# A change to a kernel

A Trainium2 kernel in raw Bass. Each change is traced through the code before it is run; then its result is given, and at the end why.

## The inputs

From the reference program:

~~~python
D_MODEL = 1024
BATCH = 1
SEQ = 256
DEPTH = 2
GRID_W = 64
CTX_LEN = 256
CHUNK = 64
GLA_HEADS = 4
GLA_DK = 64
GLA_DV = 128
GLA_GATE_RANK = 16
GLA_GATE_TAU = 16.0
ATT_Q_HEADS = 8
ATT_KV_HEADS = 2
ATT_HEAD_DIM = 64
ATT_GROUP = ATT_Q_HEADS // ATT_KV_HEADS
ROPE_AXIS_DIM = ATT_HEAD_DIM // 2
ROPE_THETA = 10000.0
Q_BLOCK = 128
HGRN_HEADS = 8
HGRN_DF = 128
HGRN_DV = D_MODEL // HGRN_HEADS
D_FF = ((8 * D_MODEL + 3 * 256 - 1) // (3 * 256)) * 256
EVEN_SIZES = (GLA_HEADS * GLA_DK, GLA_HEADS * GLA_DK, GLA_HEADS * GLA_DV, GLA_HEADS * GLA_DV, 2 * GLA_GATE_RANK,
              ATT_Q_HEADS * ATT_HEAD_DIM, ATT_KV_HEADS * ATT_HEAD_DIM, ATT_KV_HEADS * ATT_HEAD_DIM)
ODD_SIZES = (HGRN_HEADS * HGRN_DF,) * 3 + (HGRN_HEADS * HGRN_DV,) * 2
EVEN_MIX = GLA_HEADS * GLA_DV + ATT_Q_HEADS * ATT_HEAD_DIM
ODD_MIX = HGRN_HEADS * HGRN_DV
N_EVEN = (DEPTH + 1) // 2
N_ODD = DEPTH // 2
EPS = 1e-6
ADA_CHUNKS = 6
H_A = 8
Q_LORA = 256
KV_LORA = 128
NOPE_DIM = 64
def setup_inputs(seed=0):
    out = dict(first_inputs(seed))
    for name, value in second_inputs(seed + 1).items():
        if name != "x":
            out[name + "_2"] = value
    return out
def setup_inputs(seed=0):
    import zlib
    import numpy as np
    out = dict(_drawn_inputs(seed))
    spreads = {}
    factors = {'norm_post_mix': 3.748,
     'norm_pre_ffn': 3.39,
     'norm_post_ffn': 4.23,
     'gla_b_gate': 8.0,
     'gla_out_norm': 5.585,
     'att_q_norm': 8.0,
     'att_k_norm': 8.0,
     'hgrn_lower_bounds': 8.0,
     'hgrn_out_norm': 6.597,
     'norm1_g_2': 8.0,
     'norm2_g_2': 6.705,
     'mla_q_norm_g_2': 8.0,
     'mla_w_uq_2': 4.082,
     'mla_kv_norm_g_2': 8.0,
     'mla_qn_g_2': 8.0,
     'mla_kn_g_2': 8.0,
     's5_a_re_f_2': 64.0,
     's5_a_im_f_2': 59.496,
     's5_b_re_f_2': 64.0,
     's5_b_im_f_2': 64.0,
     's5_c_re_f_2': 64.0,
     's5_c_im_f_2': 64.0,
     's5_log_dt_f_2': 64.0,
     's5_a_re_b_2': 64.0,
     's5_a_im_b_2': 59.832,
     's5_b_re_b_2': 64.0,
     's5_b_im_b_2': 64.0,
     's5_c_re_b_2': 64.0,
     's5_c_im_b_2': 64.0,
     's5_log_dt_b_2': 64.0}
    for name, (base, spread) in spreads.items():
        noise = np.random.default_rng([zlib.crc32(name.encode()), seed]).standard_normal(out[name].shape)
        drawn = base * np.exp(spread * noise) if base else spread * noise
        out[name] = jnp.asarray(drawn.astype(out[name].dtype))
    for name, factor in factors.items():
        out[name] = (out[name] * factor).astype(out[name].dtype)
    return out
~~~

## The kernel

This version passes the check below. Parts that the changes do not touch are left out, as marked.

~~~python
from contextlib import ExitStack
import itertools
import math
import numpy as np
import concourse.bass as bass
from concourse import mybir
F32 = mybir.dt.float32
F32R = mybir.dt.float32r
U8 = mybir.dt.uint8
ALU = mybir.AluOpType
ACT = mybir.ActivationFunctionType
AX = mybir.AxisListType
D = 1024
KT = 8
T = 512
# ... lines 16 to 19 left out
LEVELS = (64, 32, 16, 8, 4, 2, 1)
VEC = {}
def _vec_layout():
    at = 0
# ... lines 24 to 38 left out
def _cst_layout():
    at = 0
# ... lines 41 to 47 left out
    early, at = at, stay
# ... lines 49 to 59 left out
    def then_inc(self, sem, step):
        return self
BLANK = Blank()
class Events:
    def __init__(self, nc, ctx):
        self.nc, self.ctx = nc, ctx
        self.sems, self.n, self.at, self.bank, self.ends = {}, {}, {}, {}, {}
        self.counting = True
# ... lines 68 to 79 left out
class Engine:
    def __init__(self, p, name, e, core=None, stage="start"):
        self.p, self.E, self.name, self.e, self.stage = p, p.E, name, e, stage
        self.core = {"seen": {}, "table": None, "turn": {}, "free": {}, "frees": {}} if core is None else core
        self.kind = stage.split(".")[-1]
        self.own = None
    def on(self, stage):
        return type(self)(self.p, self.name, self.e, self.core, stage)
    def sig(self, *key, bank=None):
        name = f"{self.kind}_{self.name}"
        n = self.E.up(name, (self.stage,) + key if key else None, 1)
        self.own = (name, n)
        if self.E.counting:
            self.E.ends[self.stage, self.name] = (name, n)
        if bank is not None:
            self.E.bank[(self.stage,) + key] = bank
        return self.E.sem(name), 1
    def wait_ge(self, *key, of=None):
        key = (of or self.stage,) + key if key else None
        if key is None:
            if self.own is not None:
                self._wait(*self.own)
            return None
        if key in self.E.at or not self.E.counting:
            self._wait(*self.E.at[key])
        return self.p.ps[self.E.bank[key]] if key in self.E.bank else None
# ... lines 106 to 111 left out
        for (stage, _), (name, n) in list(self.E.ends.items()):
# ... lines 113 to 117 left out
class Pe(Engine):
    def mm(self, out, w, x, start, stop):
        if self.e is None:
            return BLANK
        return self.e.matmul(out, w, x, start=start, stop=stop, skip_group_check=True)
    def mm3(self, out, w, x, start, stop):
        for n, (i, j) in enumerate(((0, 1), (0, 0), (1, 0))):
            ins = self.mm(out, w[i], x[j], start and n == 0, stop and n == 2)
        return ins
# ... lines 127 to 130 left out
    def take(self, lo=0, hi=8):
        i = lo + self.core["turn"].get((lo, hi), 0) % (hi - lo)
        self.core["turn"][lo, hi] = self.core["turn"].get((lo, hi), 0) + 1
        self.vacant(i)
        return i, self.p.ps[i]
    def vacant(self, i):
        if i in self.core["free"]:
            stage, key = self.core["free"][i]
            self.wait_ge(*key, of=stage)
    def until(self, i, *key):
        self.core["free"][i] = (self.stage, key)
class Vec(Engine):
# ... lines 143 to 155 left out
        return BLANK if self.e is None else self.e.scalar_tensor_tensor(out=out, in0=a, scalar=s, in1=b, op0=op0, op1=op1)
    def copy(self, out, a):
        return BLANK if self.e is None else self.e.tensor_copy(out, a)
# ... lines 159 to 168 left out
class Act(Engine):
    def act(self, out, a, func, scale=1.0, bias=0.0, accum=None):
        t = TABLES.get(func)
        if t and t != self.core["table"]:
            self.core["table"] = t
            if self.e is not None:
                self.e.preload_act_table_set(t)
        if self.e is None:
            return BLANK
        if accum is None:
            return self.e.activation(out, a, func, bias=bias, scale=scale)
        return self.e.activation(out, a, func, bias=bias, scale=scale, accum_out=accum)
    def copy(self, out, a, scale=None):
        if self.e is None:
            return BLANK
        return self.e.activation(out, a, ACT.Copy) if scale is None else self.e.activation(out, a, ACT.Copy, scale=scale)
class Sp(Engine):
    def dma(self, out, in_):
        return BLANK if self.e is None else self.e.dma_start(out, in_)
    def full(self, name, *key):
        n = self.E.up(name, (self.stage,) + key, 16)
        if self.E.counting:
            self.E.ends[self.stage, name] = (name, n)
        return self.E.sem(name), 16
    def slot_free(self, i):
        for stage, key in self.core["frees"].get(i, ()):
            self.wait_ge(*key, of=stage)
    def slot_until(self, i, *keys):
        self.core["frees"][i] = keys
# ... lines 198 to 205 left out
class Program:
    def __init__(self, nc, ctx, io):
        self.nc, self.ctx, self.io = nc, ctx, io
        self.E = Events(nc, ctx)
        sb = lambda n, shape, dt=F32: ctx.enter_context(nc.sbuf_tensor("sb_" + n, shape, dt))
# ... lines 211 to 214 left out
        self.H = sb("H", [128, KT, T])
# ... lines 216 to 221 left out
        self.slots = [sb(f"slot{i}", [128, 4096]) for i in range(2)]
# ... lines 223 to 232 left out
        self.PS = ctx.enter_context(nc.psum_tensor("ps", [128, 8, 512], F32))
        self.ps = [self.PS[:, i, :] for i in range(8)]
# ... lines 235 to 239 left out
        a, _ = VEC[name]
# ... lines 241 to 244 left out
    def eps(self, rows=128):
        return self.v("eps")[0:rows, 0:1]
    def hp(self, k, n):
        return self.HP[:, 0, k, 0:n], self.HP[:, 1, k, 0:n]
    def wp(self, x):
        return self.WP[:, x, 0, :], self.WP[:, x, 1, :]
# ... lines 251 to 263 left out
class Place:
    def __init__(self, room, at=0, end=None):
        self.room, self.at, self.end = room, at, end
# ... lines 267 to 273 left out
class Start:
    name = "begin.start"
    def __init__(self, p):
        self.p = p
        self.e, self.r = p.room(0, 32), p.room(32, 32)
        a, _ = VEC["c"]
        self.src = p.vec[:, a:a + 32]
    def sp(self, sp):
        p, io, sp = self.p, self.p.io, sp.on(self.name)
        sp.dma(p.vec[:, :], io["vec"]).then_inc(*sp.full("full_vec", "vec"))
        sp.dma(p.cst[:, 0:256], io["cst"][:, 0:256]).then_inc(*sp.full("full_cst", "cst"))
        sp.dma(p.X[:, :, :], io["xT"]).then_inc(*sp.full("full_x", "x"))
    def act(self, act):
        act = act.on(self.name)
        act.wait_ge("vec")
        act.act(self.e, self.src, ACT.Exp, scale=-1.0).then_inc(*act.sig("exp"))
# ... lines 290 to 304 left out
class Mods:
    def __init__(self, p, n, W, bias, blk, l, pre, post, pre2, post2, pause, bufs, more_bufs=None, kn=2):
        self.p, self.n, self.kn, self.nq = p, n, kn, 8 // kn
        self.W, self.blk, self.l, self.pause = p.io[W][l], blk, l, pause
        self.rows = ((0, 1, pre, 1.0), (1, 2, post, 0.0), (2, 4, pre2, 1.0), (2, 5, post2, 0.0))
        self.bias = VEC[bias][0] + 48 * l
        self.M, self.CO = p.MM[n % 2], p.COS[n % 2]
        self.loads = 3 * self.nq
        self.at = [bufs[g % len(bufs)] if g < 4 or more_bufs is None else more_bufs[g % len(more_bufs)] for g in range(self.loads)]
# ... lines 314 to 317 left out
    def view(self, g):
        s, buf = self.at[g]
        return s, buf.rearrange("p (k n) -> p k n", k=self.kn)
    def load(self, sp, g):
        r, q = divmod(g, self.nq)
        sp = sp.on(self.name(r))
        s, view = self.view(g)
        sp.slot_free(s)
        rows = 128 * self.kn
        src = self.W[rows * q:rows * q + rows, 2048 * r:2048 * r + 2048]
# ... lines 328 to 333 left out
    def rows_pe(self, pe, r, q):
# ... lines 335 to 339 left out
        view = self.view(self.nq * r + q)[1]
# ... lines 341 to 369 left out
    def act(self, act, parts=(0, 1, 2)):
        for r in parts:
            for _ in range((self.nq - 1) * (1 + self.pause) + 1):
                yield
            self.copy_act(act, r)
            for _ in range(self.pause):
                yield
            yield
            yield
            yield
# ... lines 380 to 404 left out
class Norm:
    def __init__(self, p, stage, n0, j, shift, mods, x=None):
        self.p, self.stage, self.n0, self.j, self.shift, self.mods = p, stage, n0, j, shift, mods
        self.x, self.bank = x, 6 if x is None else 0
# ... lines 409 to 418 left out
    def act(self, act, meanwhile=None):
        self.head_act(act, meanwhile)
        self.tail_act(act)
# ... lines 422 to 502 left out
class Resid:
    def __init__(self, p, name, down, src, n0, j, mods, sq):
        self.p, self.name, self.down, self.src, self.n0, self.j, self.mods, self.sq = p, name, down, src, n0, j, mods, sq
        self.groups = ((0, 1), (2, 3), (4, 5), (6, 7)) if down.add else ((0, 1, 2, 3, 4, 5), (6, 7))
# ... lines 507 to 530 left out
    def add_up(self, dve, t):
        n = T - self.n0
        first = [g[0] for g in self.groups if t in g][0]
# ... lines 534 to 560 left out
class Pieces:
    def __init__(self, p, name, loads):
        self.p, self.name, self.loads, self.list, self.prior = p, name, loads, [], None
        for n, (size, _) in enumerate(loads):
            self.list += [(n, c, c + 1024 >= size) for c in range(0, size, 1024)]
        self.last = [max(x for x, piece in enumerate(self.list) if piece[0] == n) for n in range(len(loads))]
    def sp(self, sp, beside=None, first=0):
        for n in range(first, len(self.loads)):
            if beside is not None and n >= 2:
                beside.sp(self.last[n - 2] - 3)
            self.load(sp, n)
    def load(self, sp, n):
        s, parts = n % 2, self.loads[n][1]
        sp.slot_free(s)
        for m, (view, src) in enumerate(parts):
            key = ("load", n) if m == len(parts) - 1 else ("load", n, m)
            sp.dma(view(self.p.slots[s]), src).then_inc(*sp.full(f"full_slot{s}", *key))
        sp.slot_until(s, (sp.stage, ("w", self.last[n])))
    def act_part(self, act, x):
        if x < len(self.list):
# ... lines 581 to 586 left out
            act.copy(self.p.WP[:, x % 4, 0, :], self.p.slots[n % 2][:, c:c + 1024]).then_inc(*act.sig("whi", x))
    def dve_part(self, dve, x):
        if x < len(self.list):
            n, c, _ = self.list[x]
            dve.wait_ge("whi", x)
            dve.sub(self.p.WP[:, x % 4, 1, :], self.p.slots[n % 2][:, c:c + 1024], self.p.WP[:, x % 4, 0, :].bitcast(F32)).then_inc(*dve.sig("w", x))
# ... lines 593 to 612 left out
def block_load(W, c0):
    view = lambda s: s[:, :].rearrange("p (k n) -> p k n", k=KT)
    return 4096, [(view, W[:, c0:c0 + 512].rearrange("(k p) n -> p k n", p=128))]
def down_loads(W, k0, k1):
    def load(a, kn):
        view = lambda s: s[:, 0:kn * D].rearrange("p (k n) -> p k n", k=kn)
        return kn * D, [(view, W[128 * a:128 * (a + kn), :].rearrange("(k p) n -> p k n", p=128))]
    return [load(a, min(4, k1 - a)) for a in range(k0, k1, 4)]
def four_pe(p, pe, pieces, x, n, u, cols):
    bs = [pe.take() for _ in range(4)]
    for k in range(KT):
# ... lines 624 to 627 left out
        pe.wait_ge("hp", k)
        for a, (b, ps) in enumerate(bs):
            c = cols(a, k) % 1024
            i = pe.mm3(ps[:, 0:n], [z[:, c:c + 128] for z in w], x(k), k == 0, k == KT - 1)
            if k == KT - 1:
                i.then_inc(*pe.sig("out", u, a, bank=b))
                pe.until(b, "taken", u, a)
        if k % 2 == 1:
            if k < KT - 1:
                i.then_inc(*pe.sig("used", y))
            else:
                pe.E.at[pe.stage, "used", y] = pe.E.at[pe.stage, "out", u, 3]
def tokens4_pe(p, pe, pieces, u):
    bs = [pe.take() for _ in range(4)]
    for k in range(KT):
        if k % 2 == 0:
            y = next(pieces)
            pe.wait_ge("w", y)
            w = p.wp(y % 4)
        c = 512 * (k % 2)
        pe.wait_ge("hp", k)
        for a, (b, ps) in enumerate(bs):
            i = pe.mm3(ps[:, :], [p.HP[:, z, k, 128 * a:128 * a + 128] for z in range(2)], [z[:, c:c + 512] for z in w], k == 0, k == KT - 1)
            if k == KT - 1:
                i.then_inc(*pe.sig("out", u, a, bank=b))
                pe.until(b, "taken", u, a)
        if k % 2 == 1:
            if k < KT - 1:
# ... lines 656 to 661 stand in the diff
        self.then = None
    def pe(self, pe, pieces):
        p, n, kt, c = self.p, self.n, self.kt, self.c
        for k in range(kt):
            y = next(pieces)
            pe.wait_ge("w", y)
            w = p.wp(y % 4)
            pe.wait_ge("xp", c, k)
            for t in range(KT):
                if k == 0:
                    pe.vacant(t)
                i = pe.mm3(p.ps[t][:, 0:n], [z[:, 128 * t:128 * t + 128] for z in w], self.bufs[k % len(self.bufs)], k == 0, k == kt - 1)
                if k == kt - 1:
                    i.then_inc(*pe.sig("sum", c, t, bank=t))
                    pe.until(t, "y", c, t)
            if k == kt - 1:
                pe.E.at[pe.stage, "used", y] = pe.E.at[pe.stage, "xused", c, k] = pe.E.at[pe.stage, "sum", c, KT - 1]
            else:
                i.then_inc(*pe.sig("used", y))
                pe.E.at[pe.stage, "xused", c, k] = pe.E.at[pe.stage, "used", y]
    def act_part(self, act, k, ready):
        if k < self.kt:
# ... lines 684 to 689 left out
            act.copy(self.bufs[k % nb][0], self.x(k)).then_inc(*act.sig("xhi", self.c, k))
    def act(self, act, ahead, ready):
# ... lines 692 to 698 left out
        if not self.last and not self.resid:
            for t in range(1, KT, 2):
                ps = act.wait_ge("sum", self.c, t)
                act.copy(self.Y[:, t, :], ps[:, 0:self.n]).then_inc(*act.sig("y", self.c, t))
# ... lines 703 to 707 left out
    def dve(self, dve, ahead):
# ... lines 709 to 724 left out
        elif not self.last:
            for t in range(0, KT, 2):
                ps = dve.wait_ge("sum", self.c, t)
                dve.copy(self.Y[:, t, :], ps[:, 0:self.n]).then_inc(*dve.sig("y", self.c, t))
class OutProj:
    def __init__(self, p, n, before, W, MIX, n0, norm, mods, prior=None):
        self.p, self.name, self.before, self.n0 = p, f"{n}.out", before, n0
        nt = T - n0
        self.pieces = Pieces(p, self.name, down_loads(W, 0, KT))
        self.pieces.prior = prior
        self.down = Down(p, 0, KT, nt, lambda k: MIX[:, k, :], [p.hp(k, nt) for k in range(KT)], p.room2(0, KT, nt),
                         last=norm, resid=None if norm else (n0, 1, mods))
        self.resid = Resid(p, f"{n}.res", self.down, self.name, n0, 1, mods, p.H) if norm else None
    def sp(self, sp):
        self.pieces.sp(sp.on(self.name))
# ... lines 740 to 745 left out
    def act(self, act):
        e = act.on(self.name)
        e.fence(*self.before)
        self.down.act(e, self.pieces.act_ahead(e), lambda *_: None)
        if self.resid:
            self.resid.act(act)
# ... lines 752 to 759 left out
class Swiglu:
    def __init__(self, p, l, n0, x, mods, prep=None):
        self.p, self.name, self.x, self.n0, self.n, self.prep = p, f"ffn{l}.up", x, n0, T - n0, prep
        n, io = self.n, p.io
        self.cut = (0, 12, 22) if n0 == 0 else (0, 22)
# ... lines 765 to 770 left out
        def up_load(g):
            cols = slice(256 * g, 256 * g + 256)
            view = lambda s: s[:, :].rearrange("p (k u n) -> p u k n", u=2, k=KT)
# ... lines 774 to 776 left out
        loads = []
        for a, b in self.parts:
            loads += [up_load(g) for g in range(a // 2, b // 2)] + down_loads(io["ffn_w_down"][l], a, b)
        self.pieces = Pieces(p, self.name, loads)
# ... lines 781 to 785 left out
    def sp(self, sp):
        for n in range(2):
            self.pieces.load(sp.on(self.name), n)
        if self.prep:
            self.prep.begin_sp(sp, (self.x[0], "tables.prep"), len(self.pieces.list))
        self.pieces.sp(sp.on(self.name), self.prep, 2)
        if self.prep:
            self.prep.sp(None)
# ... lines 794 to 796 left out
        pieces = iter(range(len(self.pieces.list)))
# ... lines 798 to 839 left out
class Squared:
    def __init__(self, p, l, n0, x, mods, prep=None):
        self.p, self.name, self.x, self.n0, self.n, self.prep = p, f"mlp{l}.up", x, n0, T - n0, prep
        n, io = self.n, p.io
        self.cut = (0, 16, 32) if n0 == 0 else (0, 32)
# ... lines 845 to 848 left out
        def up_load(g):
            view = lambda s: s[:, :].rearrange("p (k n) -> p k n", k=KT)
            return 4096, [(view, io["mlp_w1_2"][l][:, 512 * g:512 * g + 512].rearrange("(k p) n -> p k n", p=128))]
        self.parts = list(zip(self.cut, self.cut[1:]))
        loads = []
        for a, b in self.parts:
            loads += [up_load(g) for g in range(a // 4, b // 4)] + down_loads(io["mlp_w2_2"][l], a, b)
        self.pieces = Pieces(p, self.name, loads)
# ... lines 857 to 860 left out
    def sp(self, sp):
        for n in range(2):
            self.pieces.load(sp.on(self.name), n)
        if self.prep:
            self.prep.begin_sp(sp, (self.x[0],), len(self.pieces.list))
        self.pieces.sp(sp.on(self.name), self.prep, 2)
        if self.prep:
            self.prep.sp(None)
# ... lines 869 to 871 left out
        pieces = iter(range(len(self.pieces.list)))
# ... lines 873 to 876 left out
    def act(self, act):
# ... lines 878 to 880 left out
        for c, (a, b) in enumerate(self.parts):
            for g in range(a // 4, b // 4):
                for _ in range(4):
                    next(ahead)
                if c and g == a // 4:
                    e.wait_ge("xp", c - 1, self.downs[c - 1].kt - 1)
                for m in range(4):
                    ps = e.wait_ge("out", g, m)
                    e.act(self.G[:, 4 * g + m - a, :], ps[:, 0:n], ACT.Relu).then_inc(*e.sig("taken", g, m))
            self.downs[c].act(e, ahead, lambda e, k, a=a: e.wait_ge("squared", a + k))
    def dve(self, dve):
# ... lines 892 to 896 left out
        for c, (a, b) in enumerate(self.parts):
            for g in range(a // 4, b // 4):
                for _ in range(4):
                    next(ahead)
            self.downs[c].dve(e, ahead)
        if self.prep:
            self.prep.dve(None)
    def pool(self, pool):
        e = pool.on(self.name)
        for c, (a, b) in enumerate(self.parts):
            for f in range(a, b):
                x = self.G[:, f - a, :]
# ... lines 909 to 951 stand in the diff
            self.norm.parts_act(e)
        else:
            self.norm.flow_act(e)
        ahead = self.pieces.act_ahead(e)
# ... lines 956 to 968 stand in the diff
            self.norm.parts_dve(e)
        else:
            self.norm.flow_dve(e)
        beside = iter(beside)
        for x in self.pieces.dve_ahead(e):
            next(beside, None)
            next(beside, None)
        for _ in beside:
            pass
class Levels:
    def __init__(self, p, tag, before, q, ks, F, c0, nc, scale, heads, bufs, lo, hi, ready):
        self.p, self.tag, self.before, self.q, self.ks, self.F, self.c0, self.nc = p, tag, before, q, ks, F, c0, nc
        self.scale, self.heads, self.bufs, self.lo, self.hi, self.ready = scale, heads, bufs, lo, hi, ready
        self.late = (hi - lo) >= 2 * len(heads)
        self.N = len(LEVELS)
    def diagonal_pe(self, pe):
        nc, c0, tag = self.nc, self.c0, self.tag
        self.ready(pe)
        for h, (pb, sz, P, dg) in enumerate(self.heads):
            b, ps = pe.take(self.lo, self.hi)
            for c in range(nc):
                for d, kk in enumerate(dg):
                    i = pe.mm(ps[:, 128 * c:128 * c + 128], kk[pb:pb + sz, 128 * (c0 + c):128 * (c0 + c) + 128],
                              self.q[pb:pb + sz, 128 * c:128 * c + 128], d == 0, d == len(dg) - 1)
            i.then_inc(*pe.sig("diag", tag, h, bank=b))
            pe.until(b, "P", tag, -1, h)
    def products_pe(self, pe, m):
        nc, tag = self.nc, self.tag
        E, U, V = self.bufs[m % 2]
        pe.wait_ge("U", tag, m)
        pe.wait_ge("V", tag, m)
        bs = [pe.take(self.lo, self.hi) for _ in self.heads]
        for c in range(nc):
            cs = slice(128 * c, 128 * c + 128)
            for h, (pb, sz, P, dg) in enumerate(self.heads):
                b, ps = bs[h]
                i = pe.mm(ps[:, cs], U[pb:pb + sz, cs], V[pb:pb + sz, cs], True, True)
                if c == nc - 1:
                    i.then_inc(*pe.sig("prod", tag, m, h, bank=b))
# ... lines 1008 to 1014 left out
    def used(self, e, m):
        e.wait_ge("prod", self.tag, m, len(self.heads) - 1)
    def decay_act(self, act, n):
        E = self.bufs[n % 2][0]
        act.wait_ge("split", self.tag, n)
        act.act(E, E, ACT.Exp, scale=self.scale).then_inc(*act.sig("E", self.tag, n))
    def act(self, act):
        for n in range(self.N + 2):
            if n < self.N:
                self.decay_act(act, n)
            yield
    def keys_pool(self, pool, m):
        tag, nc, c0, nz = self.tag, self.nc, self.c0, self.N
        E, U, V = self.bufs[m % 2]
        pool.wait_ge("E", tag, m)
# ... lines 1030 to 1033 left out
        if len(self.ks) == 1:
            pool.mul(U, self.ks[0][:, 128 * c0:128 * (c0 + nc)], E[:, 0, :]).then_inc(*pool.sig("U", tag, m))
        else:
            cut = lambda z, d: z.rearrange("p (b h l) -> p b h l", h=2, l=LEVELS[m])[:, :, d, :]
# ... lines 1038 to 1062 left out
    def split_dve(self, dve, n):
        tag, nc, c0, nz = self.tag, self.nc, self.c0, self.N
        L = LEVELS[n]
        E = self.bufs[n % 2][0]
# ... lines 1067 to 1072 left out
        F = self.F
# ... lines 1074 to 1079 left out
    def queries_dve(self, dve, m):
        E, U, V = self.bufs[m % 2]
# ... lines 1082 to 1103 left out
class Across:
    def __init__(self, p, tag, before, q, ks, F, q0, nq, scale, W, Q, heads, chunks, lo, hi):
        self.p, self.tag, self.before, self.q, self.ks, self.F, self.q0, self.nq = p, tag, before, q, ks, F, q0, nq
        self.scale, self.W, self.Q, self.heads, self.chunks, self.lo, self.hi = scale, W, Q, heads, chunks, lo, hi
# ... lines 1108 to 1110 left out
    def keys_dve(self, dve):
# ... lines 1112 to 1116 left out
        for s in range(2):
            w, x, e = self.W[s], self.W[2 + s], self.W[4 + s]
            K = lambda c: w[:, 128 * c:128 * c + 128]
# ... lines 1120 to 1150 left out
    def groups(self, h):
        pb, sz = self.heads[h][0:2]
        K = lambda s, j: self.W[s][pb:pb + sz, 128 * j:128 * j + 128]
# ... lines 1154 to 1181 left out
class Readout:
    def __init__(self, p, tag, og, gain, dst, n, tmp, lo, hi=None):
        self.p, self.tag, self.og, self.gain, self.dst, self.n, self.tmp, self.lo, self.hi = p, tag, og, gain, dst, n, tmp, lo, hi
        self.sums = slice(0, n) if hi else slice(n, 2 * n)
    def pe(self, pe):
        pe.wait_ge("osq", self.tag)
        b, ps = pe.take(self.lo, self.hi) if self.hi else (self.lo, self.p.ps[self.lo])
# ... lines 1189 to 1191 left out
    def act(self, act, *key):
        self.square(act, *key)
        self.root(act)
    def square(self, act, *key):
        ps = act.wait_ge(*key)
# ... lines 1197 to 1199 left out
        ps = act.wait_ge("osum", self.tag)
        act.act(r, ps[:, self.sums], ACT.Ln, scale=1.0 / 128, bias=self.p.eps()).then_inc(*act.sig("oln", self.tag))
        act.wait_ge()
        act.act(r, r, ACT.Exp, scale=-0.5).then_inc(*act.sig("or", self.tag))
    def dve(self, dve, *key):
        ps = dve.wait_ge(*key)
# ... lines 1206 to 1209 left out
class RmsHeads:
    def __init__(self, p, tag, x, mat, K, n, dh, gain, tmp, lo, hi):
        self.p, self.tag, self.x, self.mat, self.K, self.n, self.dh, self.gain = p, tag, x, mat, K, n, dh, gain
        self.r, self.sq, self.lo, self.hi = tmp[0], tmp[1], lo, hi
    def pe(self, pe):
        K = self.K
        pe.wait_ge("hsq", self.tag)
        b, ps = pe.take(self.lo, self.hi)
# ... lines 1218 to 1221 left out
    def root(self, act):
        K = self.K
        ps = act.wait_ge("hsum", self.tag)
# ... lines 1225 to 1227 left out
    def act(self, act):
        self.square(act)
        self.root(act)
# ... lines 1231 to 1233 left out
class Rope:
    def __init__(self, p, tag, x, K, mat, cs, sn, tmp, lo, hi):
        self.p, self.tag, self.x, self.K, self.mat, self.cs, self.sn = p, tag, x, K, mat, cs, sn
        self.tmp, self.lo, self.hi = tmp, lo, hi
    def pe(self, pe):
        K = self.K
        b, ps = pe.take(self.lo, self.hi)
# ... lines 1241 to 1244 left out
        ps = dve.wait_ge("rot", self.tag)
# ... lines 1246 to 1250 left out
class Attend:
    def __init__(self, p, tag, units, scale, st, sb, tb, vb):
        self.p, self.tag, self.units, self.scale, self.st = p, tag, units, scale, st
        self.sb, self.tb, self.vb = sb, tb, vb
# ... lines 1255 to 1264 left out
    def values(self, pe, u):
        p, tag = self.p, self.tag
        heads, nk, g, c, dst = self.units[u]
# ... lines 1268 to 1296 left out
    def copies(self, act, u):
# ... lines 1298 to 1302 left out
        if len(self.tb) == 2:
            act.wait_ge("tr", tag, u, 1)
            act.copy(PT[:, :, 0:nk], p.PS[:, self.tb[0]:self.tb[0] + 2, 0:nk]).then_inc(*act.sig("pt", tag, u, 1))
        else:
            for h in range(2):
                act.wait_ge("tr", tag, u, h)
                act.copy(PT[:, h, 0:nk], p.ps[self.tb[0]][:, 0:nk]).then_inc(*act.sig("pt", tag, u, h))
    def gather(self, act, u):
        p, tag = self.p, self.tag
        heads, nk, g, c, dst = self.units[u]
        if dst is not None:
            act.wait_ge("pv", tag, u)
            act.copy(dst, p.ps[self.vb]).then_inc(*act.sig("att", tag, g))
# ... lines 1316 to 1337 left out
class Even:
    LAG = 4
    def __init__(self, p, mods, next_mods, before, params):
        self.p, self.mods, self.more, self.before, self.params = p, mods, next_mods, before, params
        io = p.io
        W = io["even_w_in"][0]
        place = Place(p.room, 8192)
        self.gw = place(2 * 256)
        self.q, self.k, self.og = place(2, T), place(2, T), place(4, T)
# ... lines 1347 to 1367 stand in the diff
        low = Place(p.room, 0, 8192)
        self.F = [low(2, 4, 128) for _ in range(2)]
        self.gp, self.norms = low(T), [(low(T), low(T))]
        SC = 1.0 / 16.0
        bufs = [(low(2, T), low(T), low(T)) for _ in range(2)]
        self.norms.append((self.gp, low(T)))
        self.logs = [b[1:3] for b in bufs]
# ... lines 1375 to 1378 left out
        room = p.slots[sa]
        self.PP = [p.slots[sp_][:, 2048 * h:2048 * h + 2048].rearrange("p (j x) -> p j x", j=4) for h in range(2)]
        self.levels, self.across, self.reads = [], [], []
        for m in range(2):
# ... lines 1383 to 1385 left out
            self.levels.append(Levels(p, m, b1, qm, ks[0:1], self.F[m], 0, 4, SC, heads, bufs[::-1] if m else bufs, 0, 3, lambda e, m=m: e.wait_ge("B", m, 1)))
            self.across.append(Across(p, m, b2, qm, ks, self.F[m], 0, 4, SC, WW, QQ, heads, (0, 1, 2, 3), 0, 3))
            self.reads.append([Readout(p, (m, h), self.og[:, 2 * m + h, :], p.v("gla_n"), p.H[:, 2 * m + h, :], T, self.norms[h], 0, 3) for h in range(2)])
        spare = Place(lambda at, *shape: shaped(p.cst, at, NCST, shape), NEARLY)
        tmps, rt = [(spare(T), spare(T)) for _ in range(2)], spare(TC)
        xs = [(kk[:, 0, :], "ak_n"), (self.aq[:, 0, :], "aq_n"), (self.aq[:, 1, :], "aq_n"),
              (kk[:, 1, :], "ak_n"), (self.aq[:, 2, :], "aq_n"), (self.aq[:, 3, :], "aq_n")]
# ... lines 1393 to 1405 left out
    def diag(self, si, off):
        v = self.p.slots[si][:, off:off + 128]
        return bass.AP(v.tensor, v.offset, [list(v.ap[0]), [640, 4], [1, 128]])
    def sp(self, sp):
        p, e = self.p, sp.on("even.in")
# ... lines 1411 to 1413 left out
        e.dma(self.m, p.io["msk"]).then_inc(*e.full("full_late", "late_m"))
        e.dma(self.gw[0:32], p.io["gla_gw"]).then_inc(*e.full("full_late", "late_gw"))
        e.dma(p.cst[:, 256:NEARLY], p.io["cst"][:, 256:NEARLY]).then_inc(*e.full("full_late", "late"))
# ... lines 1417 to 1421 left out
    def late_mods(self, s):
        r, k = divmod(s - 1, 4)
        return ((self.mods, 1), (self.mods, 2), (self.more, 0), (self.more, 1), (self.more, 2))[r] + (k,) if 0 <= r < 5 else (None, None, None)
    def unit(self, s):
        return s - self.LAG if 0 <= s - self.LAG < len(self.attend.units) else None
    def item(self, s):
        return s if 0 <= s < len(self.items) else None
    def halving(self, s):
# ... lines 1430 to 1436 stand in the diff
            pe.until(b, "logit_taken", m, d)
    def gates_act(self, act, s):
        if s < 4:
            m, d = divmod(s, 2)
            Lt, aL = self.logs[s % 2]
            ps = act.wait_ge("logit", m, d)
            if s >= 2:
# ... lines 1444 to 1460 left out
    def linear_pe(self, pe, s):
        for m in range(2):
            if s == self.VALUES[m]:
                for h in range(2):
# ... lines 1465 to 1471 left out
                    i.then_inc(*pe.sig("values", m, h, bank=b))
# ... lines 1473 to 1484 left out
    def linear_act(self, act, s):
        for m in range(2):
# ... lines 1487 to 1494 left out
            for h in range(2):
                read = self.reads[m][h]
                if s == self.VALUES[m]:
                    ps = act.wait_ge("values", m, h)
                    act.copy(read.dst, ps[:, :]).then_inc(*act.sig("ocopy", m, h))
# ... lines 1500 to 1646 left out
class Odd:
    def __init__(self, p, mods, next_mods, before):
        self.p, self.mods, self.more, self.before = p, mods, next_mods, before
        W = self.W = p.io["odd_w_in"][0]
        self.norm = Norm(p, "odd.in", 0, 0, 0, mods, ("ffn0.res", "x"))
        self.pieces = Pieces(p, "odd.in", [block_load(W, 3072), block_load(W, 3584)] + [self.head_load(h) for h in range(8)])
# ... lines 1653 to 1665 left out
        MIX = p.H[:, :, 0:TC]
# ... lines 1667 to 1677 left out
    def head_load(self, h):
        view = lambda s, a: s[:, :].rearrange("p (k n) -> p k n", k=KT)[:, :, 128 * a:128 * a + 128]
# ... lines 1680 to 1686 left out
    def sp(self, sp):
        e = sp.on("odd.in")
        g = iter(range(12))
        for n in range(10):
            for _ in range((0, 0, 0, 1, 0, 1, 2, 1, 2, 2)[n]):
                self.more.load(sp, next(g))
            self.pieces.load(e, n)
            if n == 2:
                e.fence(*self.before)
        for m in g:
            self.more.load(sp, m)
        self.out.sp(sp)
# ... lines 1699 to 1794 left out
        b, ps = e.take(6, 7)
# ... lines 1796 to 1843 left out
        for _ in range(4):
# ... lines 1845 to 1850 left out
        pieces = iter(range(8))
# ... lines 1852 to 1860 left out
    def act(self, act):
# ... lines 1862 to 1864 left out
        for u in range(2):
            for _ in range(4):
                next(ahead)
            for a in range(4):
                ps = e.wait_ge("out", u, a)
                e.copy(self.V[:, 4 * u:4 * u + 4, a, :], ps[:, :].rearrange("p (h x) -> p h x", h=4)).then_inc(*e.sig("taken", u, a))
# ... lines 1871 to 1880 left out
    def dve(self, dve):
# ... lines 1882 to 1884 left out
        for _ in range(8):
            next(ahead)
# ... lines 1887 to 1899 left out
        self.out.pool(pool)
class Mla:
    LAG = 5
    def __init__(self, p, mods, next_mods, before):
        self.p, self.mods, self.more, self.before = p, mods, next_mods, before
        io = p.io
        W = io["w_in_2"][0]
# ... lines 1907 to 1921 stand in the diff
        self.su, (za, zb) = 1, p.slots[2:4]
        s = p.slots[self.su]
        self.tmps = [(low(T), low(T)), (s[:, 2560:3072], s[:, 3072:3584])]
        rt, self.t1 = s[:, 3584:3584 + TC], s[:, 3840:3968]
        self.QH, self.KH = low(4, T), low(4, T)
        self.wu, self.wk = s[:, 0:1536].rearrange("p (k n) -> p k n", k=2), s[:, 1536:2560]
        place = Place(p.room, top)
        P = [place(2, T), place(2, T), low(2, T), za[:, 2048:3072].rearrange("p (h n) -> p h n", h=2)]
        st = {"P": P[0:2], "PT": P[2:4], "m": place(32), "r": place(2, 32)}
        self.kvnorm = RmsHeads(p, "kv", self.ckv, "ones", 128, T, 128, p.v("mkv_n"), self.tmps[0], 0, 3)
# ... lines 1932 to 1937 left out
        for m, c in itertools.product(range(4), range(4)):
# ... lines 1939 to 1941 left out
            units.append((heads, nk, m, c, p.H[:, m, :] if c == 3 else None))
# ... lines 1943 to 1947 left out
        D = [za[:, 0:1024], za[:, 1024:2048], za[:, 3072:4096], place(1024)]
# ... lines 1949 to 1953 left out
        at, n = 1536 * hh + (0, 512, 1024, 1280)[J], T if J < 2 else TC
# ... lines 1955 to 1959 left out
    def early_sp(self, sp):
        p, e = self.p, sp.on("mla.in")
        e.fence("0.prep", "odd.in", "odd.mix")
        e.dma(p.X[:, :, 0:TC], p.io["x2T"]).then_inc(*e.full("full_x", "x"))
        e.dma(p.cst[:, NSTAY:NLATE], p.io["cst2"]).then_inc(*e.full("full_cst", "cst2"))
    def sp(self, sp):
# ... lines 1966 to 1969 left out
        e.dma(self.wu, io["mla_w_uq_2"][0].rearrange("(k p) n -> p k n", p=128)).then_inc(*e.full(f"full_slot{self.su}", "wu"))
        e.dma(self.wk, io["mla_w_ukv_2"][0]).then_inc(*e.full(f"full_slot{self.su}", "wk"))
# ... lines 1972 to 1977 left out
    def latents_pe(self, e):
        p = self.p
        b, ps = e.take(0, 3)
# ... lines 1981 to 1983 left out
        i.then_inc(*e.sig("cqsum", bank=b))
        e.until(b, "cqln")
        self.kvnorm.pe(e)
    def latents_act(self, e):
        p = self.p
        for m in range(2):
            e.act(self.tmps[1][m], self.cq[:, m, :], ACT.Square).then_inc(*e.sig("cqsq", m))
        self.kvnorm.square(e)
        ps = e.wait_ge("cqsum")
# ... lines 1993 to 2014 left out
        b, ps = e.take(0, 3)
# ... lines 2016 to 2029 left out
    def make_act(self, e, n):
        h, y = divmod(n, 2)
        ps = e.wait_ge("made", h, y)
        self.ring_free(e, h)
        dst = self.KH[0:64, h % 4, :] if y else self.QH[0:96, h % 4, :]
# ... lines 2035 to 2059 left out
    def blocks(self, s):
        r = s - 4
        at = lambda lag: (r - lag) // 4 if r >= lag and (r - lag) % 4 == 0 and (r - lag) // 4 < 4 else None
# ... lines 2063 to 2065 left out
    def retention_pe(self, e, s):
# ... lines 2067 to 2069 left out
        scores, values, centre, scale = self.blocks(s)
# ... lines 2071 to 2090 left out
        if scores is not None:
# ... lines 2092 to 2094 left out
            bs = [e.take(0, 3) for _ in range(2)]
# ... lines 2096 to 2107 left out
        scores, values, centre, scale = self.blocks(s)
# ... lines 2109 to 2148 left out
        scores, values, centre, scale = self.blocks(s)
# ... lines 2150 to 2166 left out
    def retention_pool(self, g):
        p = self.p
        B = lambda x, m: x[:, 128 * m:128 * m + 128]
        F, R = self.F, self.Rv
# ... lines 2171 to 2191 left out
        mods = self.more.pe(pe)
# ... lines 2193 to 2224 left out
        mods = self.more.act(act)
# ... lines 2226 to 2255 left out
        mods = self.more.dve(dve)
# ... lines 2257 to 2295 left out
    for _ in gen:
        pass
class S5Params:
    ROOM = 18944
    SMALL = 544
    def __init__(self, p):
# ... lines 2302 to 2305 left out
        self.W, self.CA, self.P = dram("w", 4, 128, 4096), dram("ca", 4, 128, 5120), dram("p", 4, 128, 4096)
# ... lines 2307 to 2422 left out
class S5Prepare:
    ORDER = ("W0", "W1", "W2", "W3", "P0", "P1", "R0", "R1", "R2", "R3", "R4", "P2", "P3")
    def __init__(self, p, d, params):
        self.p, self.d, self.params, self.name = p, d, params, f"{d}.prep"
        z = p.cst[:, NSTAY:NCST]
        self.out = [z[:, 1024 * i:1024 * i + 1024] for i in range(2)]
        self.src = z[:, 2048:3072]
# ... lines 2430 to 2436 left out
        n, at = 0, {}
# ... lines 2438 to 2446 left out
        self.pieces = pieces
# ... lines 2448 to 2451 left out
    def sp(self, x):
        while self.sp_next is not None and self.sp_next <= self.due(x):
            self.sp_next = next(self.sp_work, None)
    def load_half(self, e, fh, n):
        src = self.p.io["s5m"][self.d][2 * n:2 * n + 2, :, 16 * fh:16 * fh + 16, :]
# ... lines 2457 to 2473 left out
        at = self.ends()[0]
# ... lines 2475 to 2492 left out
        self.pieces = pieces
# ... lines 2494 to 2503 left out
    def work(self, e):
        jf = lambda z: z.rearrange("p (j f x) -> p j f x", j=4, f=4)
        fj = lambda z: z.rearrange("p (f j x) -> p j f x", j=4, f=4)
        half = lambda z, i: z[:, 512 * i:512 * i + 512]
        e.wait_ge("small")
        n = 0
        for fh in range(2):
            for what in self.ORDER:
                kind, k = what[0], int(what[1])
# ... lines 2513 to 2515 left out
                src = [jf(half(self.src, i)) for i in range(2)]
# ... lines 2517 to 2547 left out
class S5:
# ... lines 2549 to 2551 left out
    def __init__(self, p, mods, before, params):
        self.p, self.mods, self.before, self.params = p, mods, before, params
# ... lines 2554 to 2562 left out
        self.W, self.W3 = p.slots[0][:, 0:3072], [p.slots[0][:, 3072:4096], place(1024)]
# ... lines 2564 to 2575 left out
        buf, at = (self.W3[u % 2], 0) if s == 3 else (self.W, 1024 * s)
        return buf[:, at + 512 * i + 128 * f:at + 512 * i + 128 * f + 128]
    def sp(self, sp):
# ... lines 2579 to 2616 left out
        for s, key in enumerate((("resp", 3, 3), ("scanned", 2), ("scanned", 3))):
# ... lines 2618 to 2620 left out
        W = io["s5_w_glu_2"][0]
        for g in range(4):
            e.slot_free(g)
            for a in range(2):
                src = W[:, D * a + 256 * g:D * a + 256 * g + 256].rearrange("(k p) n -> p k n", p=128)
# ... lines 2626 to 2646 left out
    def inputs_pe(self, e, u):
        d, fh = divmod(u, 2)
        U = self.p.H
# ... lines 2650 to 2652 left out
        for i in range(2):
            bs = [e.take(4 * i, 4 * i + 4) for j in range(4)]
# ... lines 2655 to 2732 left out
    def outputs_pe(self, e, u):
        d, fh = divmod(u, 2)
        U = self.p.H
# ... lines 2736 to 2738 left out
        for f in range(4):
            F = 4 * fh + f
# ... lines 2741 to 2844 left out
class First:
    def __init__(self, p, mods, even, params):
        self.start, self.mods, self.norm, self.params = Start(p), mods, even.proj.norm, params
    def sp(self, sp):
        self.params.load_sp(sp)
        self.start.sp(sp)
        for g in range(4):
            self.mods.load(sp, g)
        self.params.store_sp(sp)
# ... lines 2854 to 2857 left out
    def act(self, act):
        self.start.act(act)
        self.params.act(act)
        act.on(Start.name).wait_ge("x")
        self.norm.head_act(act.on(self.norm.stage))
        together(self.mods.act(act, (0,)))
# ... lines 2864 to 2871 left out
class Last:
    def __init__(self, p, before):
        self.p, self.before = p, before
    def sp(self, sp):
        e = sp.on("end.store")
        for a in range(0, KT, 2):
            e.wait_ge("y", 0, a + 1, of=self.before)
            e.dma(self.p.io["outX"][:, a:a + 2], self.p.X[:, a:a + 2, TC:T]).then_inc(*e.full("stored", "out", a))
        e.wait_ge("out", KT - 2)
def constants():
# ... lines 2882 to 2936 left out
    for li, L in enumerate(LEVELS):
        same = p[:, None] // (2 * L) == p[None] // (2 * L)
        half = (p // L) % 2
# ... lines 2940 to 2995 left out
def build(nc, shapes):
    io = {}
    for name, (shape, dt) in shapes.items():
        io[name] = nc.dram_tensor(name, shape, dt, kind="ExternalInput").ap()
    io["outX"] = nc.dram_tensor("outX", (128, KT, TC), F32, kind="ExternalOutput").ap()
# ... lines 3001 to 3071 left out
~~~

## The check

Each version is built for the chip and then run in the instruction-level simulator with its race detector on. The run must end, and the outputs must be finite and agree with the reference within bounds. A version can fail by a data race, a semaphore race, a deadlock, NaN or inf, wrong values, a read of memory that it has not written, or a refusal by the build. The simulator fills memory that was never written with NaN and refuses most reads of bytes that still belong to an earlier tile.

## Change 1, to the kernel above

~~~diff
--- before.py
+++ after.py
@@ -656,6 +656,31 @@
                 i.then_inc(*pe.sig("used", y))
             else:
                 pe.E.at[pe.stage, "used", y] = pe.E.at[pe.stage, "out", u, 3]
+def narrow_pe(p, pe, pieces, u, blocks):
+    bs = []
+    for k in range(KT):
+        if k % 2 == 0:
+            y = next(pieces)
+            pe.wait_ge("w", y)
+            w = p.wp(y % 4)
+        pe.wait_ge("hp", k)
+        for a, (kind, c0, m, at, _) in enumerate(blocks):
+            if k == 0:
+                bs.append(pe.take())
+            b, ps = bs[a]
+            cut = [z[:, 512 * (k % 2) + c0:512 * (k % 2) + c0 + m] for z in w]
+            if kind == "tokens":
+                i = pe.mm3(ps[:, 0:m], [p.HP[:, z, k, 128 * at:128 * at + 128] for z in range(2)], cut, k == 0, k == KT - 1)
+            else:
+                i = pe.mm3(ps[0:m, :], cut, p.hp(k, T), k == 0, k == KT - 1)
+            if k == KT - 1:
+                i.then_inc(*pe.sig("out", u, a, bank=b))
+                pe.until(b, "taken", u, a)
+        if k % 2 == 1:
+            if k < KT - 1:
+                i.then_inc(*pe.sig("used", y))
+            else:
+                pe.E.at[pe.stage, "used", y] = pe.E.at[pe.stage, "out", u, len(blocks) - 1]
 class Down:
     def __init__(self, p, c, kt, n, x, bufs, Y, add=False, last=False, resid=None):
         self.p, self.c, self.kt, self.n, self.x, self.bufs, self.Y, self.add, self.last, self.resid = p, c, kt, n, x, bufs, Y, add, last, resid
@@ -909,43 +934,24 @@
                 e.wait_ge("taken", f // 4, f % 4)
                 e.mul(x, x, x).then_inc(*e.sig("squared", f))
 class Projections:
-    def __init__(self, p, name, W, blocks, mods, outs, rest_load, rest, rest_view, x=None):
-        self.p, self.name, self.outs, self.rest, self.early = p, name, outs, rest, x is None
-        self.pieces = Pieces(p, name, [block_load(W, c0) for c0 in blocks])
+    def __init__(self, p, name, loads, mods, outs, x=None):
+        self.p, self.name, self.outs, self.early = p, name, outs, x is None
+        self.pieces = Pieces(p, name, loads)
         self.norm = Norm(p, name, 0, 0, 0, mods, x)
-        self.rest_slot, self.rest_load = len(blocks) % 2, rest_load
-        self.rest_w = rest_view(p.slots[self.rest_slot])
     def sp(self, sp, first=0):
-        e = sp.on(self.name)
-        self.pieces.sp(e, None, first)
-        s = self.rest_slot
-        e.slot_free(s)
-        for m, (view, src) in enumerate(self.rest_load):
-            key = ("rest",) if m == len(self.rest_load) - 1 else ("rest_part", m)
-            e.dma(view(self.p.slots[s]), src).then_inc(*e.full(f"full_slot{s}", *key))
-        e.slot_until(s, (self.name, ("rest", len(self.rest) - 1)))
+        self.pieces.sp(sp.on(self.name), None, first)
     def pe(self, e):
         p = self.p
         if not self.early:
             self.norm.pe(e)
         pieces = iter(range(len(self.pieces.list)))
-        for u, (kind, _) in enumerate(self.outs):
+        for u, (kind, outs) in enumerate(self.outs):
             if kind == "tokens":
                 tokens4_pe(p, e, pieces, u)
+            elif kind == "narrow":
+                narrow_pe(p, e, pieces, u, outs)
             else:
                 four_pe(p, e, pieces, lambda k: p.hp(k, T), T, u, lambda a, k: 512 * k + 128 * a)
-        e.wait_ge("rest")
-        w = self.rest_w
-        for u, (kind, c0, m, po, _) in enumerate(self.rest):
-            b, ps = e.take(0, 4)
-            for k in range(KT):
-                e.wait_ge("h", k)
-                if kind == "tokens":
-                    i = e.mm(ps[:, 0:m], p.H[:, k, 128 * po:128 * po + 128], w[:, k, c0:c0 + m], k == 0, k == KT - 1)
-                else:
-                    i = e.mm(ps[po:po + m, :], w[:, k, c0:c0 + m], p.H[:, k, :], k == 0, k == KT - 1)
-            i.then_inc(*e.sig("rest", u, bank=b))
-            e.until(b, "rest_taken", u)
     def act(self, e):
         if self.early:
             self.norm.tail_act(e)
@@ -956,13 +962,15 @@
         for u, (kind, outs) in enumerate(self.outs):
             for _ in range(4):
                 next(ahead)
-            for a, (dst, func, scale) in enumerate(outs):
+            for a, out in enumerate(outs):
                 ps = e.wait_ge("out", u, a)
-                e.act(dst, ps[:, :], func, scale=scale).then_inc(*e.sig("taken", u, a))
-        for u, (kind, c0, m, po, dst) in enumerate(self.rest):
-            ps = e.wait_ge("rest", u)
-            src = ps[:, 0:m] if kind == "tokens" else ps[po:po + m, :]
-            e.copy(dst, src).then_inc(*e.sig("rest_taken", u))
+                if kind == "narrow":
+                    rows, _, m, at, dst = out
+                    i = e.copy(dst, ps[:, 0:m] if rows == "tokens" else ps[at:m, :])
+                else:
+                    dst, func, scale = out
+                    i = e.act(dst, ps[:, :], func, scale=scale)
+                i.then_inc(*e.sig("taken", u, a))
     def dve(self, e, beside=()):
         if self.early:
             self.norm.late_dve(e)
@@ -1347,21 +1355,19 @@
         self.z, self.aq, self.kk = place(T), place(4, T), place(2, T)
         self.vg, self.va = place(4, T), place(4, 128)
         q, k, kk, va = self.q, self.k, self.kk, self.va
-        n = 32 + 256
-        view = lambda s: s[:, 0:KT * n].rearrange("p (k n) -> p k n", k=KT)
+        view = lambda s: s[:, :].rearrange("p (k n) -> p k n", k=KT)
         rows = "(k p) n -> p k n"
-        rest_load = [(lambda s: view(s)[:, :, 0:32], W[:, 1536:1568].rearrange(rows, p=128)),
-                     (lambda s: view(s)[:, :, 32:288], W[:, 2080:2336].rearrange(rows, p=128))]
+        cut = lambda c, n: lambda s: view(s)[:, :, c:c + n]
+        narrow = [(cut(0, 32), W[:, 1536:1568].rearrange(rows, p=128)), (cut(32, 64), W[:, 2080:2144].rearrange(rows, p=128)),
+                  (cut(96, 128), W[:, 2080:2208].rearrange(rows, p=128)), (cut(224, 192), W[:, 2144:2336].rearrange(rows, p=128))]
         self.proj = Projections(
-            p, "even.in", W, (0, 512, 1568, 1024), mods,
-            [("features", [(q[:, 0, :], ACT.Copy, 0.125), (q[:, 1, :], ACT.Copy, 0.125), (k[:, 0, :], ACT.Copy, 1.0), (k[:, 1, :], ACT.Copy, 1.0)]),
+            p, "even.in", [block_load(W, 1568), block_load(W, 0), (4096, narrow)] + [block_load(W, c0) for c0 in (512, 1024)], mods,
+            [("features", [(self.aq[:, m, :], ACT.Copy, 1.0) for m in range(4)]),
+             ("features", [(q[:, 0, :], ACT.Copy, 0.125), (q[:, 1, :], ACT.Copy, 0.125), (k[:, 0, :], ACT.Copy, 1.0), (k[:, 1, :], ACT.Copy, 1.0)]),
+             ("narrow", [("features", 0, 32, 0, self.z[0:32, :])] + [("features", 32 + 128 * g, 128, 0, kk[:, g, :]) for g in range(2)]
+              + [("tokens", 288, 128, j, va[:, j, :]) for j in range(4)]),
              ("tokens", [(self.vg[:, j, :], ACT.Copy, 1.0) for j in range(4)]),
-             ("features", [(self.aq[:, m, :], ACT.Copy, 1.0) for m in range(4)]),
-             ("features", [(self.og[:, m, :], ACT.Silu, 1.0) for m in range(4)])],
-            rest_load,
-            [("features", 0, 32, 0, self.z[0:32, :])]
-            + [("features", 32 + 64 * g, 64, 64 * half, kk[64 * half:64 * half + 64, g, :]) for g in range(2) for half in range(2)]
-            + [("tokens", 160, 128, j, va[:, j, :]) for j in range(4)], view)
+             ("features", [(self.og[:, m, :], ACT.Silu, 1.0) for m in range(4)])])
         top = place.at
         assert top == S5Params.ROOM
         self.m = p.room(top, 7, 128)
@@ -1430,7 +1436,7 @@
         return divmod(s - self.LAG, 7) if 0 <= s - self.LAG < 14 else None
     FIRST, VALUES = (4, 13), (12, 19)
     def logits_pe(self, pe):
-        pe.wait_ge("rest_taken", 0, of="even.in")
+        pe.wait_ge("taken", 2, 0, of="even.in")
         for m, d in itertools.product(range(2), range(2)):
             b, ps = pe.take(3, 7)
             pe.mm(ps[:, :], self.gw[0:32, 256 * d + 128 * m:256 * d + 128 * m + 128], self.z[0:32, :], True, True).then_inc(*pe.sig("logit", m, d, bank=b))
@@ -1907,15 +1913,15 @@
         place = Place(p.room, 8192)
         self.rq, self.rk, self.rg, self.rv = (place(4, T) for _ in range(4))
         self.cq, self.ckv, self.kr = place(2, T), place(T), place(T)
-        view = lambda s: s[:, 0:KT * 416].rearrange("p (k n) -> p k n", k=KT)
+        narrow = [(lambda s: s[:, :].rearrange("p (k n) -> p k n", k=KT)[:, :, 0:416], W[:, 0:416].rearrange("(k p) n -> p k n", p=128))]
         cp = lambda x, sc=1.0: [(x[:, m, :], ACT.Copy, sc) for m in range(4)]
         self.proj = Projections(
-            p, "mla.in", W, (416, 928, 1440, 1952), mods,
-            [("features", cp(self.rq)), ("features", cp(self.rk, 0.125)), ("tokens", cp(self.rv)),
-             ("features", [(self.rg[:, m, :], ACT.Silu, 1.0) for m in range(4)])],
-            [(view, W[:, 0:416].rearrange("(k p) n -> p k n", p=128))],
-            [("features", 128 * m, 128, 0, self.cq[:, m, :]) for m in range(2)]
-            + [("features", 256, 128, 0, self.ckv), ("features", 384, 32, 64, self.kr[64:96, :])], view, ("ffn1.res", "x"))
+            p, "mla.in", [block_load(W, 416), (4096, narrow)] + [block_load(W, c0) for c0 in (928, 1440, 1952)], mods,
+            [("features", cp(self.rq)),
+             ("narrow", [("features", 128 * m, 128, 0, self.cq[:, m, :]) for m in range(2)]
+              + [("features", 256, 128, 0, self.ckv), ("features", 320, 96, 64, self.kr[64:96, :])]),
+             ("features", cp(self.rk, 0.125)), ("tokens", cp(self.rv)),
+             ("features", [(self.rg[:, m, :], ACT.Silu, 1.0) for m in range(4)])], ("ffn1.res", "x"))
         top = place.at
         low = Place(p.room, 0, 8192)
         self.vv = low(4, T)
~~~

### Trace

1. Hunks, in order.
- `narrow_pe` is new: PE only, `pe.take()` banks from 0 to 7, keys `out`, `taken`, `used`, `w`, `hp`.
- `Projections` drops the rest load, `rest`, `rest_taken`, the PE read of `p.H` and `wait_ge("h", k)`; slots 0/1 now pass only through `Pieces`.
- `Projections.act` takes narrow blocks with `e.copy`, key `taken, u, a`.
- Even: five loads (1568, 0, narrow, 512, 1024), five outs, destinations `aq`, `q`, `k`, `z`, `kk`, `va`, `vg`, `og`.
- `logits_pe` waits on `taken, 2, 0` in place of `rest_taken, 0`.
- Mla: five loads (416, narrow, 928, 1440, 1952), narrow second; `cq`, `ckv`, `kr`.

2. Are loads and outs paired? Even: pieces 0-3 come from columns 1568.., out 0 is `aq`; pieces 4-7 from column 0, out 1 is `q,k`; pieces 8-11 narrow, out 2; 12-15 from 512 to `vg`; 16-19 from 1024 to `og`. The old pairing 0 to q/k, 512 to `vg`, 1568 to `aq`, 1024 to `og` is kept. Mla: 416 to `rq`, narrow, 928 to `rk`, 1440 to `rv`, 1952 to `rg`. All match.

3. Are the narrow columns right? Even per k: 0-31 gate, 32-95 from W 2080-2143, 96-223 from W 2080-2207, 224-415 from W 2144-2335. Block g=0 uses 32-159: W 2080-2143 twice. Block g=1 uses 160-287: W 2144-2207 (96+64), then 224-287, which is W 2144-2207 again. The old rows put head g's 64 columns in both halves, so `kk` agrees. Values 288-415 are W 2208-2335; the old 160-287 of its view was the same. For Mla, `320, 96, 64` uses columns 320-415, and `ps[64:96]` is 384-415, the old `384, 32`. Correct.

4. The act copy reads 1024 columns per piece, and columns 416-511 of every k are not loaded by narrow. Unwritten bytes? Even narrow is n=2, slot 0, after `block_load(W, 1568)` filled all 4096 columns there. Mla narrow is n=1, slot 1, which Even's n=1 full block filled long before. The stale values go into `WP`, but `cut` ends at `c0 + m`, at most 416, so no matmul uses them.

5. Does the narrow DMA signal correctly? Four parts increment `full_slot0` by 16 each; keys `("load", 2, 0..2)` and then `("load", 2)`, whose count includes all four. The Trainium skill's DMA page warns that an intermediate value proves nothing when DMAs share a semaphore; here the awaited value is the sum of all four, so it proves all of them. The next load into slot 0 (n=4) first passes `sp.slot_free(s)`, holding `("w", last[2])` = `w, 11`. The DVE `w` waits on `whi`, so both readers are done. The destination ranges are disjoint.

6. Operands. `narrow_pe` uses 128 contraction rows, and outputs `ps[0:32]`, `ps[0:96]`, `ps[0:128]` starting at partition 0, N=512; token blocks N=128. Each fits one 2 KiB bank. ACT reads `ps[64:96, :]` from partition 64, a quadrant start, into `kr[64:96]`. The sliced `wp` and `HP` operands are the same tensors that `four_pe` and `tokens4_pe` use. The Trainium skill does not say that a float32r stationary operand must be 128 columns wide, and the float32r builder rule is not printed.

7. Banks in Even, counting from turn 0: u=0 takes 0-3, u=1 takes 4-7, u=2 takes seven: 0-6; u=3 takes 7,0,1,2; u=4 takes 3-6. In u=2 the takes come one by one at k=0, all distinct since 7 < 8. Bank 6 waits on `taken, 1, 2`, bank 0 on `taken, 0, 0`. Each bank has one accumulation group, opened by start at k=0, n=0; seven interleaved groups lie in seven banks, so no first flag clears another's bits.

8. Can ACT and PE block each other? ACT at u=2 runs four `next(ahead)` before it takes u=2. The body of `act_ahead` is not printed. Suppose it copies four ahead: pieces 12-15 need `used` 8-11. `used` 11 is set to `out, 2, 6`, the last narrow block. That needs PE past `vacant` for banks 0-6, that is `taken` of u=0 and u=1, both issued by ACT earlier. At u=3 the banks 7,0,1,2 need `taken, 1, 3` and `taken, 2, 0..2`, likewise earlier. At u=4, banks 3-6 need `taken, 2, 3..6`, also before ACT's u=3 loop. No cycle. Lists: 5 outs of 4 nexts against 20 pieces, equal. DVE's loop follows `dve_ahead` generically.

9. `used` keys: y for k=1,3,5 gets a signal after the last block of the odd k; k=7 gets the alias `out, u, len(blocks) - 1`, existing index 6 or 3. `w` is fetched on even k; `512 * (k % 2)` picks the half of the piece. First trip k=0 half 0, middle k=3 half 512, last k=7 half 512. Consistent.

10. The weaker wait: `taken, 2, 0` is followed on ACT by the `vg` and `og` evacuations. Does it cover `z`? Narrow block 0 writes `z[0:32]`, so yes. Do logit banks still hold outputs? `take(3, 7)` gives banks 3-6, and the `fence` on `even.in` waits on ACT's last signal, `taken, 4, 3`. Its completion on ACT's FIFO also covers `taken, 4, 0..2` and `taken, 3, *`, bank 7 included. Whatever the rotation, that wait in `fence` decides.

11. Removed `wait_ge("h", k)` and PE reads of `p.H`: `linear_act` later copies into `read.dst`, a slice of `p.H`. PE now reads `HP` only, after `hp`; ACT had waited on `out`, hence behind all `hp` writers. Removing this reader makes no new hazard here.

12. Even now takes 23 instead of 16 from (0, 8), Mla 20. `Down` uses `pe.vacant(t)`, and the take paths use `free`. `Norm` and `Attend` use fixed banks whose guards are not printed; nothing printed shows a miss. Other readers of `kk`, `va`, `cq`, `kr` wait in unprinted lines; `fence` walks `E.ends`, whose ACT entry is now `taken, 4, 3`, the last evacuation.

13. Slot reuse: five loads before and after, last in slot 0, slot 1 last by n=3. Mla's `wu` and `wk` enter slot 1, where n=3 is guarded by `slot_until`; the `slot_free` line before them is not printed.

14. Weighing: layout, pairing, counts and waits all agree. The riskiest new access is the seven-bank narrow group against ACT's evacuations, closed by `self.vacant(i)` in `take` with `pe.until(b, "taken", u, a)`. The remaining doubt is in unprinted fixed-bank users and the float32r widths. The forecast is a pass.

Verdict before the run: it passes the check (chance of passing: 77 in 100).

### Result

The version passed the check.

## Why change 1 passed

A near version read memory that it had not written, or went out of bounds:

~~~text
RuntimeError: Attempt to read data for sbuf tensor sb_slot1 (id: 19) accessed memory that's partially uninitialized
~~~

From that version to this one:

~~~diff
--- before.py
+++ after.py
@@ -1362,10 +1362,10 @@
                   (cut(96, 128), W[:, 2080:2208].rearrange(rows, p=128)), (cut(224, 192), W[:, 2144:2336].rearrange(rows, p=128))]
         self.proj = Projections(
-            p, "even.in", [block_load(W, 0), (4096, narrow)] + [block_load(W, c0) for c0 in (512, 1568, 1024)], mods,
-            [("features", [(q[:, 0, :], ACT.Copy, 0.125), (q[:, 1, :], ACT.Copy, 0.125), (k[:, 0, :], ACT.Copy, 1.0), (k[:, 1, :], ACT.Copy, 1.0)]),
+            p, "even.in", [block_load(W, 1568), block_load(W, 0), (4096, narrow)] + [block_load(W, c0) for c0 in (512, 1024)], mods,
+            [("features", [(self.aq[:, m, :], ACT.Copy, 1.0) for m in range(4)]),
+             ("features", [(q[:, 0, :], ACT.Copy, 0.125), (q[:, 1, :], ACT.Copy, 0.125), (k[:, 0, :], ACT.Copy, 1.0), (k[:, 1, :], ACT.Copy, 1.0)]),
              ("narrow", [("features", 0, 32, 0, self.z[0:32, :])] + [("features", 32 + 128 * g, 128, 0, kk[:, g, :]) for g in range(2)]
               + [("tokens", 288, 128, j, va[:, j, :]) for j in range(4)]),
              ("tokens", [(self.vg[:, j, :], ACT.Copy, 1.0) for j in range(4)]),
-             ("features", [(self.aq[:, m, :], ACT.Copy, 1.0) for m in range(4)]),
              ("features", [(self.og[:, m, :], ACT.Silu, 1.0) for m in range(4)])])
         top = place.at
@@ -1437,5 +1437,5 @@
     FIRST, VALUES = (4, 13), (12, 19)
     def logits_pe(self, pe):
-        pe.wait_ge("taken", 1, 0, of="even.in")
+        pe.wait_ge("taken", 2, 0, of="even.in")
         for m, d in itertools.product(range(2), range(2)):
             b, ps = pe.take(3, 7)
~~~

The easiest place to break is the narrow load. Its four parts fill columns 0–31, 32–95, 96–223 and 224–415 of each 512-wide `k` row, so 96 columns per row, 416–511, are never loaded. The piece copy does not know this: `act.copy(self.p.WP[:, x % 4, 0, :], self.p.slots[n % 2][:, c:c + 1024])` reads whole 1024-column pieces, and `dve.sub` reads them again.

The load order protects this. In `[block_load(W, 1568), block_load(W, 0), (4096, narrow)]` the narrow load is n=2, in slot 0, which `block_load(W, 1568)` filled completely as n=0. The gap therefore holds old weights. Those reach `WP`, but no matmul takes them, because `cut` ends at most at column 416 of its half.

In the near version, `[block_load(W, 0), (4096, narrow)]` made the narrow load n=1, the first `even.in` load into slot 1. The message names `sb_slot1` as partially uninitialized. The reader is likely the ACT copy of piece 4, the first to read that load. The rule is the check's: a copy such as this one may not read unwritten memory. Mla's narrow load is n=1 too, but Even's `block_load(W, 0)` has by then filled slot 1.

The trace in hindsight. The forecast was right. Step 4 decided it: it asked about columns 416–511, found slot 0 already filled at n=2, and bounded `cut` at 416. Step 14 named the seven-bank group as the riskiest access, while the near run shows the gap of step 4 was the place that broke.

Step 6's doubt about narrow float32r operands and step 12's doubt about fixed-bank users are settled for the build and simulator only; a chip is not run. Step 8 supposed the body of `act_ahead`; steps 12 and 13 left waits in unprinted lines open.

To carry over. When a partial load is put through a copy that reads whole pieces, check which earlier load wrote the remaining bytes of that same slot, and that the order of loads puts a full one there first.
